# A change to a kernel

A Trainium2 kernel in raw Bass. Each change is traced through the code before it is run; then its result is given, and at the end why.

## The inputs

From the reference program:

~~~python
D_MODEL = 1024
BATCH = 1
SEQ = 512
DEPTH = 2
HEAD_DIM = 64
RET_HEADS = 4
RET_DK = 64
RET_DV = 128
DIL_HEADS = 4
SB_HEADS = 4
MIX_WIDTH = RET_HEADS * RET_DV + DIL_HEADS * HEAD_DIM + SB_HEADS * HEAD_DIM
IN_SIZES = (RET_HEADS * RET_DK, RET_HEADS * RET_DK, RET_HEADS * RET_DV, RET_HEADS * RET_DV,
            DIL_HEADS * HEAD_DIM, DIL_HEADS * HEAD_DIM, DIL_HEADS * HEAD_DIM,
            SB_HEADS * HEAD_DIM, SB_HEADS * HEAD_DIM, SB_HEADS * HEAD_DIM)
IN_WIDTH = sum(IN_SIZES)
D_FF = 2816
BLOCK = 128
RET_CHUNK = 128
WINDOWS = (128, 512, 2048)
DILATIONS = (1, 4, 16)
ROPE_THETA = 10000.0
ALPHA = (2.0 * DEPTH) ** 0.25
BETA = (8.0 * DEPTH) ** -0.25
LN_EPS = 1e-5
GN_EPS = 1e-6
FFN_RES = 0.5
N_MOD = 9
ROT_DIM = HEAD_DIM // 4
ROPE_THETA_2 = 500000.0
A_HEADS = (D_MODEL // 2) // (2 * HEAD_DIM)
B_HEADS = (D_MODEL // 2) // HEAD_DIM
KV_LORA = D_MODEL // 4
IDX_HEADS = 4
IDX_DIM = 64
TOPK_MAX = 256
QBLOCK = 128
C_WIDTH = D_MODEL // 2
CONV_W = 3
def setup_inputs(seed=0):
    out = dict(first_inputs(seed))
    for name, value in second_inputs(seed + 1).items():
        if name != "x":
            out[name + "_2"] = value
    return out
def setup_inputs(seed=0):
    import zlib
    import numpy as np
    out = dict(_drawn_inputs(seed))
    spreads = {}
    factors = {'g_xattn_2': 8.0,
     'g_mem_2': 5.845,
     'gq_x_2': 8.0,
     'gk_x_2': 8.0,
     'lam_q1_2': 6.734,
     'lam_q2_2': 6.533,
     'g_kv_b_2': 5.274,
     'gq_b_2': 8.0,
     'gk_b_2': 8.0,
     'g_kidx_2': 3.614,
     'pool_scale_2': 3.533}
    for name, (base, spread) in spreads.items():
        noise = np.random.default_rng([zlib.crc32(name.encode()), seed]).standard_normal(out[name].shape)
        drawn = base * np.exp(spread * noise) if base else spread * noise
        out[name] = __import__('jax').numpy.asarray(drawn.astype(out[name].dtype))
    for name, factor in factors.items():
        out[name] = (out[name] * factor).astype(out[name].dtype)
    return out
~~~

## The kernel

This version passes the check below. Parts that the changes do not touch are left out, as marked.

~~~python
from contextlib import ExitStack
import numpy as np
import concourse.bass as bass
from concourse import mybir
F32 = mybir.dt.float32
F32R = mybir.dt.float32r
I32 = mybir.dt.int32
ALU = mybir.AluOpType
ACT = mybir.ActivationFunctionType
AXX = mybir.AxisListType.X
P = 128
S = 512
D = 1024
NT = D // P
# ... lines 15 to 26 left out
NS = 3
NW = 2
VEC = {}
def _vec_layout():
    at = 0
    for name, n in (("c", 8), ("b_ada", 144), ("ln_gain", 48), ("ln_bias", 48), ("g_mix", 16),
# ... lines 33 to 39 stand in the diff
NVEC = _vec_layout()
class Use:
    def __init__(self, i, after):
        self.i, self.after = i, after
class Ring:
    def __init__(self, ids):
        self.ids, self.after, self.busy, self.n = list(ids), {}, set(), 0
    def spare(self):
        return len(self.ids) - len(self.busy)
    def take(self, among=None):
        for _ in self.ids:
            i = self.ids[self.n % len(self.ids)]
            self.n += 1
            if i not in self.busy and (among is None or i in among):
                self.busy.add(i)
                return Use(i, self.after.get(i))
        assert False, "no buffer is free"
    def free(self, use, *events):
        self.busy.discard(use.i)
        self.after[use.i] = list(events)
class Chunk:
    def __init__(self, j, ws):
        self.j, self.ws = j, ws
class Norm:
    def __init__(self, sid, s, free):
        self.sid, self.s, self.free, self.acc = sid, s, free, None
class Plan:
    def __init__(self, stream):
        self.steps = []
        self.stream, self.order = stream, []
        self.banks, self.held = Ring(range(6)), Ring((6, 7))
        self.tmp, self.small, self.yr = Ring(range(6)), Ring(range(8)), Ring(range(2))
        self.taken = self.nsplit = self.nw = 0
# ... lines 73 to 78 left out
        self.pid = self.hv = self.av = self.nid = 0
        self.xv = [0] * NT
        self.hfree = self.rbfree = None
        self.whole()
    def add(self, step, *args):
        self.steps.append((step, args))
# ... lines 85 to 87 left out
    def issue(self, j):
        if self.stream and j < len(self.stream):
            self.add("issue", j, *self.stream[j][:2], self.staged.get(j - NS))
    def split(self, j):
        ws = self.nw % NW
        self.nw += 1
        self.place[j] = ws
        self.add("split", j, ws, self.stream[j][0], self.wfree[ws])
        self.staged[j] = [("w.lo", j)] + ([("uv", j)] if self.stream[j][3] else [])
        self.issue(j + NS)
        return j, ws, self.stream[j][0]
# ... lines 99 to 106 left out
    def take(self, name, idx, raw=False, ada=True, late=False):
        j = self.taken
        self.taken += 1
        self.order.append((name, idx, raw, late))
        if raw:
            return Chunk(j, None)
        if self.stream:
            assert self.stream[j] == (name, idx, raw, late)
            done = 0
            for i in range(j, min(len(self.stream), j + NS)):
                if self.stream[i][2]:
                    continue
                done += i > j
                if done > NW - 1:
                    break
                if i >= self.nsplit:
                    self.add("low", *self.split(i))
                    self.nsplit = i + 1
        self.due += self.rate if ada else 0
        if self.due >= 1:
            self.due -= 1
            self.ada()
        return Chunk(j, self.place.get(j, 0))
    def release(self, ch, event):
        self.age += 1
        if self.age == 2:
            self.ada_flush()
        self.wfree[ch.ws] = event
    def ada(self):
# ... lines 136 to 141 left out
        ch = self.take("w_ada", l * 36 + c, True)
        if self.ada_acc is None:
            self.ada_acc = self.tmp.take(range(6))
        acc, q = self.ada_acc, self.tmp.take()
# ... lines 146 to 149 left out
        if c % 2:
            self.ada_acc, self.ada_wait, self.age = None, (l, c, acc), 0
    def ada_flush(self):
        if self.ada_wait:
            self.ada_mod(*self.ada_wait)
        self.ada_wait = None
    def ada_mod(self, l, c, acc):
        b = self.banks.take()
        self.add("ada_sum", l, c, acc, b)
# ... lines 159 to 188 stand in the diff
        if self.ada_wait and (l, which * 4 + 3) >= (self.ada_wait[0], self.ada_wait[1] - 1):
            self.ada_flush()
    def feat(self, ch, kt, nc, t, x, ver, n=S, m=P, off=None):
        b = self.banks.take()
        self.pid += 1
        for k in range(0, kt, 4):
# ... lines 195 to 198 left out
    def feat2(self, ch, kt, x, ver, eager=False, n=S, order=None):
# ... lines 200 to 204 left out
    def begin(self, ch, kt, n, x, ver, order=None, wide=(P, P)):
        bs = [self.banks.take(), self.banks.take()]
        self.pid += 2
        return ch, self.pid - 1, kt, n, bs, x, ver, list(order or range(kt)), wide
# ... lines 209 to 214 left out
    def toks(self, ch, kt, nc, tiles, x, ver, c0=0, n=None):
# ... lines 216 to 219 left out
            self.add("mmt", self.pid, ch, kt, nc, i, tiles, c0, n, b, x, ver)
# ... lines 221 to 223 left out
    def upd(self, n, b, pid, gate=None):
# ... lines 225 to 251 left out
    def late(self, norm, names, wide=(P, P), total=None):
        sid, s, out = norm.sid, norm.s, []
        su, uv, var = self.small.take(), self.held.take(), self.held.take()
        def part(which, ch, pid, kt, n, bs, x, ver, ks, wide, i0, i1):
            self.add("mm2", pid, ch, kt, n, bs, x, ver, ks, wide, i0, i1, (sid, s, uv, which))
            self.tick()
# ... lines 258 to 267 left out
        low = self.ahead()
        one = self.begin(self.take(*names[0], ada=False, late=True), 8, S, "g", sid, wide=wide)
# ... lines 270 to 280 left out
        for n, after in ((1, ("ln.fold", sid, 8)), (5, ("ln.fold", sid, 9)), (6, ("ln.fold", sid, 7))):
# ... lines 282 to 290 left out
        low = self.ahead()
        two = self.begin(self.take(*names[1], ada=False, late=True), 8, S, "g", sid)
# ... lines 293 to 307 left out
        low = self.ahead()
# ... lines 309 to 315 left out
        self.xv = [v + 1 for v in self.xv]
# ... lines 317 to 326 left out
        for q, _ in total:
# ... lines 328 to 336 left out
    def squares(self, sid, acc):
        return [(acc[0], ("xs", sid, NT - 3)), (acc[1], ("xq", sid, NT - 2)), (acc[2], ("xq", sid, NT - 1))]
    def to_h(self, n0=0, n1=NT):
        qs = {}
        for n in range(n0, n1 + 1):
            if n < n1:
                qs[n] = self.tmp.take()
# ... lines 344 to 357 stand in the diff
        self.add("gate", l, which, w, s)
        return s, ("gate", l, which)
    def scaled(self, sid, s, hv, xv, total):
# ... lines 361 to 368 left out
    def rms_norm(self, name, l, total, meanwhile=None):
        rid, low = self.new(), None
        st, y = self.held.take(), self.yr.take()
        self.add("rms_a", rid, total, st, y)
        for q, _ in total:
# ... lines 374 to 377 left out
        else:
            low = self.ahead()
        b, qs = self.banks.take(), []
# ... lines 381 to 389 left out
    def ffn(self, kind, names, l, groups, gate, mean, norm=None, nxt=None, root=None, raw=None):
        total, after, rb = (self.new(), []), None, []
        if root:
            self.active.append(self.root(root, rb))
        afree = [None, None]
        for gi, (g0, G) in enumerate(groups):
            self.av += 1
            av, a = self.av, gi % 2
            for mi in range(G // 2):
                idx, first = l * names["n_up"] + g0 // 2 + mi, gi == 0 and mi == 0
                qs = []
                if first and norm:
                    one, two, afree[1] = self.late(norm, ((names["gate"], idx), (names["up"], idx)))
                    for (q, pid, su, col), (r, pid2, *_) in zip(one, two):
                        self.add("act_late", pid, q, su, col)
                        self.add("glu_late", pid, q, pid2, r, su, col + 2)
                        self.tmp.free(r, ("glu", pid2))
# ... lines 407 to 412 stand in the diff
                    q = self.tmp.take()
                    if kind == "swiglu":
# ... lines 415 to 462 left out
    def project_out(self, name, idx0, kt, nc, x, ver, gate, mean, order=None, nxt=None, raw=None):
        total, done, per = (self.new(), []), [], nc // P
        after = self.norm(*nxt) if nxt else None
# ... lines 466 to 489 left out
        for _ in range(self.burst):
# ... lines 491 to 622 left out
        one, two, free = self.late(norm, (("w_in", l * 12 + 9), ("w_in", l * 12 + 10)))
# ... lines 624 to 628 left out
        hv = self.hv
# ... lines 630 to 658 left out
        order = (6, 7, 0, 1, 2, 3, 4, 5)
        for i, n in enumerate(order[:6]):
            self.add("m_part", l, n, i % 2, self.hv, self.hfree)
        self.tmp.ids = [i for i in self.tmp.ids if i not in extra]
        gate = self.gate(l, 5, 1.0)
# ... lines 664 to 667 left out
    def attend(self, kind, l, h, i, n, cell, last, free=None):
# ... lines 669 to 694 left out
        for _ in range(24):
# ... lines 696 to 734 left out
        def proj(idx, key, t0, col, stat=True, eager=False):
# ... lines 736 to 788 left out
        one, two, free = self.late(norm, (("w_kiwi", 0), ("w_in_e", 7)), (P, 4), total)
        hv, ew = self.hv, self.small.take()
# ... lines 791 to 796 left out
        for (key, t), (q, pid, su, col) in zip((("ki", 0), ("wi", 0), ("qi", 0), ("qi", 1)), one + two):
# ... lines 798 to 841 left out
        small = self.small.take()
# ... lines 843 to 919 left out
        ch = self.take("w_kv_up", 0)
# ... lines 921 to 976 left out
        self.tmp.ids = [i for i in self.tmp.ids if i not in extra]
        self.reserve, self.depth = 0, 6
    def odd_mixer(self, total):
        hv, rb = self.hv, []
# ... lines 981 to 1028 left out
        self.tmp.ids = [i for i in self.tmp.ids if i not in extra]
    def cross(self, l, name):
# ... lines 1031 to 1080 left out
        def tiles_of(ch, x, ver, X, n0, n, eager=False):
# ... lines 1082 to 1089 left out
        def kproj(c):
            sq, _ = tiles_of(self.take("wkv_x", l * 4 + c), "m", l, "kx", 2 * c, 256)
            later.append(head_norm("kx", [2 * c, 2 * c + 1], sq))
        def vproj(c, ch=None):
# ... lines 1094 to 1109 left out
        taken = []
# ... lines 1111 to 1128 left out
        self.burst, self.depth = 1, 6
        self.small.free(sg, ("hn", l, "qx", 3))
# ... lines 1131 to 1139 stand in the diff
        for l in range(2):
            self.rate = (0.86, 0.72)[l]
            norm = self.ffn("swiglu", ffn1, l, FFN_GROUPS, [2, None], "ln", norm, (l, 0, (l, 3, 4)))
# ... lines 1143 to 1161 left out
        self.at, self.sems = {}, None
class Dry:
    def then_inc(self, *a):
        return self
    def take(self, *a, **k):
        return self
# ... lines 1168 to 1170 left out
class Engine:
# ... lines 1172 to 1174 left out
    def wait_ge(self, *events):
        for event in events:
            if event is None or not self.live:
                continue
            if isinstance(event, list):
                self.wait_ge(*event)
                continue
            sem, n = self.book.at[event]
            if self.seen.get(sem, 0) < n:
                self.seen[sem] = n
                self.i.wait_ge(self.book.sems[sem], n)
    def up(self, sem, *event, by=1):
        self.n[sem] = self.n.get(sem, 0) + by
        assert not self.live or self.book.at[event] == (sem, self.n[sem]), event
# ... lines 1189 to 1200 stand in the diff
    def mul(out, lhs, rhs, start=True, stop=True):
        return pe.matmul(out, lhs, rhs, start=start, stop=stop, skip_group_check=True)
    def mul3(out, ah, al, bh, bl, start, stop):
        mul(out, ah, bh, start, False)
        mul(out, ah, bl, False, False)
        return mul(out, al, bh, False, stop)
    def stat(b, col, step, src, rhs, start, stop, n=1, tiles=4):
# ... lines 1208 to 1224 left out
    def mm(pid, ch, kt, nc, a, M, N, b, x, ver, k0, k1):
# ... lines 1226 to 1236 left out
    def mm2(pid, ch, kt, N, bs, x, ver, ks, wide, i0, i1, uv=None):
# ... lines 1238 to 1252 left out
    def weight_sums(ch, k, wide, start, stop, sid, s, b, which):
        w = m.STAGE[:, ch.j % NS, 0:NT * sum(wide)].rearrange("p (k n) -> p k n", k=NT)
        if start:
            e.wait_ge(("ln.c", sid, 3), ("uv.out", sid, 0) if which else b.after)
# ... lines 1257 to 1261 left out
    def mmt(pid, ch, kt, nc, i, tiles, c0, n, b, x, ver):
# ... lines 1263 to 1268 left out
        for k in range(kt):
            e.wait_ge((x[0] + ".lo", ver, k))
            xh, xl = m.parted(x, k)
            ins = mul3(out, xh[:, i * P:(i + 1) * P], xl[:, i * P:(i + 1) * P], wh[:, k, c0:c0 + n],
# ... lines 1273 to 1287 stand in the diff
    def ln_mean(sid, acc, mean):
        e.wait_ge(("xs", sid, NT - 1), mean.after)
        mul(m.bank(mean), m.col1024.to_broadcast([P, P]), m.tmp(acc)).then_inc(*e.up("pe_norm", "ln.mean", sid))
    def ln_var(sid, sq, var):
# ... lines 1292 to 1308 left out
    def rms_b(rid, name, l, y, b, qs, xv, hfree, hv, low_of):
# ... lines 1310 to 1381 left out
        for q, key, t, col in pend:
# ... lines 1383 to 1437 left out
    def po_mm(g, b, hv):
        e.wait_ge(("wp", 0), ("wp", 1), ("po.lo", g), b.after)
        ins = mul3(m.bank(b), m.WP[:, 0, g * P:(g + 1) * P], m.WP[:, 1, g * P:(g + 1) * P], m.PH[:, :], m.PL[:, :], True, True)
        ins.then_inc(*e.up("pe_proj", "po.mm", g))
    def xm_stat(l, q, b):
        e.wait_ge(("xm.s", l, 7), b.after)
        stat(m.bank(b), 0, 1, m.tmp(q), m.col1024, True, True, tiles=2).then_inc(*e.up("pe_norm", "xm.st", l))
    def xm_spread(l, y, b):
        e.wait_ge(("rs", "xm%d" % l), b.after)
        spread(m.bank(b), m.y(y), range(2)).then_inc(*e.up("pe_norm", "xm.sp", l))
# ... lines 1448 to 1453 left out
    def hn_out(l, X, heads, i, y, b, sg):
        e.wait_ge(("rs", "hn%d%s%d" % (l, X, heads[0])), b.after)
# ... lines 1456 to 1462 stand in the diff
        pos_mm=pos_mm, lam=lam, e_stat=e_stat, g_turn=g_turn, g_scale=g_scale, e_rope=e_rope, e_wi_turn=e_wi_turn,
        ix_score=ix_score, ea_score=ea_score, ea_turn=ea_turn, ea_av=ea_av, ck_stat=ck_stat, ck_scale=ck_scale,
        an_stat=an_stat, an_out=an_out, po_mm=po_mm, xm_stat=xm_stat, xm_spread=xm_spread, hn_stat=hn_stat, hn_out=hn_out))
def run(plan, program):
    for step, args in plan.steps:
        if step in program:
            program[step](*args)
def scalar(e, m, plan):
    act = e.i
    def copy(out, src):
        return act.activation(out, src, ACT.Copy)
    def begin():
        e.wait_ge(("vec",))
        act.activation(m.COND[:, :], m.vec("c", 0, 8), ACT.Silu).then_inc(*e.up("act_misc", "cond"))
    def split(j, ws, name, wfree):
# ... lines 1478 to 1491 stand in the diff
        e.wait_ge(("proj", pid), q.after)
        act.activation(m.tmp(q), m.bank(b), ACT.Silu).then_inc(*e.up("act_ffn", "act", pid))
    def hg(name, l, n, v, free, hv):
        e.wait_ge(xe(n, v), free)
        act.activation(m.HH[:, n, :], m.XR[:, n, :], ACT.Identity, scale=m.vec(name, l * 8 + n)).then_inc(
            *e.up("act_h", "h.hi", hv, n))
    def root(rid, y, b, free):
        e.wait_ge(("rms.rs", rid), free)
        act.activation(m.R2, m.bank(b), ACT.Square).then_inc(*e.up("act_root", "rb2", rid))
        copy(m.RB, m.bank(b)).then_inc(*e.up("act_root", "rb", rid))
    def a_part(av, a, k, q, src, free):
        e.wait_ge(src, free)
        copy(m.AH[a][:, k, :], m.tmp(q)).then_inc(*e.up("act_part", "a.hi", av, k))
    def xsq(sid, n, v, acc, q):
        e.wait_ge(xe(n, v), q.after)
        act.activation(m.tmp(q), m.XR[:, n, :], ACT.Square).then_inc(*e.up("act_sq", "xq", sid, n))
    def xg(sid, s, n, v, free):
# ... lines 1509 to 1511 left out
    def ln_sub(sid, xv, mean, sq):
# ... lines 1513 to 1518 left out
    def ln_h(sid, rs, s, hfree, hv, qs, n0, n1):
# ... lines 1520 to 1531 left out
        act.activation(m.tmp(q), m.tmp(q), ACT.Silu, bias=m.small(su)[:, 4 + col:5 + col]).then_inc(*e.up("act_ffn", "act", pid))
# ... lines 1533 to 1537 left out
    def rms_b(rid, name, l, y, b, qs, xv, hfree, hv, low_of):
# ... lines 1539 to 1661 left out
    def o_part(n, hv, hfree):
        e.wait_ge(("o.p", 0, n), hfree)
        copy(m.HH[:, n, :], m.t["gc"][:, n, :]).then_inc(*e.up("act_h", "r.hi", hv, n))
# ... lines 1665 to 1667 left out
    def xm_part(l, k, b, q):
        e.wait_ge(("xm.q", l, k))
        copy(m.MH[:, k, :], m.tmp(q)[:, 0:256]).then_inc(*e.up("act_part", "m.hi", l, k))
    def x_copy(l, X, h, n, pid, b, q):
        e.wait_ge(("proj", pid))
        copy(m.t[X][:, h, :], m.bank(b)[:, 0:n]).then_inc(*e.up("act_evict", "x.p", l, X, h))
        e.wait_ge(q.after)
        act.activation(m.tmp(q)[:, 0:n], m.bank(b)[:, 0:n], ACT.Square).then_inc(*e.up("act_sq", "x.sq", l, X, h))
    def x_vcopy(l, c, pid, b):
        e.wait_ge(("proj", pid))
# ... lines 1678 to 1684 stand in the diff
        ea_av=ea_av, ck_part=ck_part, e_vb=e_vb, an_sq=an_sq, an_out=an_out, o_wp=o_wp, po_mean=po_mean,
        po_mm=po_mm, o_part=o_part, xm_sq=xm_sq, xm_part=xm_part, x_copy=x_copy, x_vcopy=x_vcopy))
def vector(e, m, plan):
# ... lines 1688 to 1714 left out
    def h_low(hv, n, src):
        e.wait_ge(("h.hi", hv, n))
        dve.tensor_tensor(m.HL[:, n, :], src, m.HH[:, n, :].bitcast(F32), ALU.subtract).then_inc(
            *e.up("dve_h", "h.lo", hv, n))
    def low(j, ws, name, quarters=range(4)):
# ... lines 1720 to 1722 left out
        ins = dve.tensor_tensor(m.WL[:, ws, a:z], m.STAGE[:, j % NS, a:z], m.WH[:, ws, a:z].bitcast(F32), ALU.subtract)
# ... lines 1724 to 1727 left out
    def ada_rows(l, c, j, acc, q):
        w = (m.WA[:, c, :] if j is None else m.STAGE[:, j % NS, :]).rearrange("p (k n) -> p k n", k=8)
        sums = m.tmp(acc)[:, c % 2 * 256:c % 2 * 256 + 256], m.tmp(q)[:, 0:256]
        e.wait_ge(("wa", c) if j is None else ("w.land", j), ("cond",), acc.after, q.after)
        for k in range(8):
# ... lines 1733 to 1735 left out
            else:
                e.wait_ge(("ada.k", l, c, k - 2))
                ins = dve.scalar_tensor_tensor(dst, w[:, k, :], cond, dst, ALU.mult, ALU.add)
            ins.then_inc(*e.up("dve_ada", "ada.k", l, c, k))
        e.wait_ge(("ada.k", l, c, 7))
        dve.tensor_tensor(sums[0], sums[0], sums[1], ALU.add).then_inc(*e.up("dve_ada", "ada", l, c))
    def ada_bias(l, c, n, b):
        at = l * 72 + 2 * c
# ... lines 1744 to 1762 stand in the diff
        dve.tensor_scalar(m.small(s)[:, 0:8], g, w, w, ALU.mult, ALU.add).then_inc(*e.up("dve_mod", "gate", l, which))
    def upd(n, v, b, pid, gate):
        x = m.XR[:, n, :]
        e.wait_ge(("proj", pid), xe(n, v - 1))
        if gate:
            e.wait_ge(gate[1])
# ... lines 1769 to 1772 left out
    def ln_coef2(sid, l, idx, name, s):
# ... lines 1774 to 1776 left out
        dve.tensor_tensor(A, gain, g, ALU.mult).then_inc(*e.up("dve_mod", "ln.c", sid, 1))
        dve.tensor_tensor(B, beta, g, ALU.mult).then_inc(*e.up("dve_mod", "ln.c", sid, 3))
        dve.tensor_copy(AG, gain).then_inc(*e.up("dve_mod", "ln.c", sid, 4))
        dve.tensor_copy(AB, beta).then_inc(*e.up("dve_mod", "ln.c", sid, 5))
    def ln_coef(sid, l, idx, nxt, s):
        gain, beta = m.vec("ln_gain", l * 24 + idx * 8, 8), m.vec("ln_bias", l * 24 + idx * 8, 8)
        A, B, AG, AB = (m.small(s)[:, 8 * i:8 * i + 8] for i in range(4))
        sh, sc = (m.MOD[:, nxt[0] * 72 + 8 * w:nxt[0] * 72 + 8 * w + 8] for w in nxt[1:])
        e.wait_ge(mod_events(nxt[0], nxt[2]), s.after)
        dve.tensor_scalar(AG, sc, 1.0, None, ALU.add).then_inc(*e.up("dve_mod", "ln.c", sid, 0))
        e.wait_ge(("ln.c", sid, 0))
        dve.tensor_tensor(A, gain, AG, ALU.mult).then_inc(*e.up("dve_mod", "ln.c", sid, 1))
        dve.tensor_tensor(AB, beta, AG, ALU.mult).then_inc(*e.up("dve_mod", "ln.c", sid, 2))
        e.wait_ge(("ln.c", sid, 2), mod_events(nxt[0], nxt[1]))
        dve.tensor_tensor(B, AB, sh, ALU.add).then_inc(*e.up("dve_mod", "ln.c", sid, 3))
        e.wait_ge(("ln.c", sid, 3))
        dve.tensor_scalar(AG, gain, ALPHA, None, ALU.mult).then_inc(*e.up("dve_mod", "ln.c", sid, 4))
        dve.tensor_scalar(AB, beta, ALPHA, None, ALU.mult).then_inc(*e.up("dve_mod", "ln.c", sid, 5))
    def xg(sid, s, n, v, free):
# ... lines 1796 to 1798 left out
    def ln_sub(sid, xv, mean, sq):
# ... lines 1800 to 1814 left out
        for t, rows in enumerate(wide):
# ... lines 1816 to 2004 left out
        rows = 4 if key == "wi" else P
# ... lines 2006 to 2019 left out
        ins = dve.tensor_tensor(v[:, :, 0:own], src, w, ALU.add)
# ... lines 2021 to 2115 left out
        dst, by = ((gc, gc), (gc, m.R2), (m.t["u"][:, n, 2:S + 2], gc), (m.t["z"][:, n, 16:S + 16], m.RB))[part]
# ... lines 2117 to 2121 left out
    def cv(n, k, rb):
        acc, u, w = m.t["gc"][:, n, :], m.t["u"][:, n, :], m.vec("conv_w", 4 * k + n) if k < 3 else None
# ... lines 2124 to 2156 left out
    def x_gain(l, s):
        e.wait_ge(s.after)
        dve.tensor_scalar(m.small(s)[:, 0:1], m.vec("gq_x", l), 128.0 ** -0.5, None, ALU.mult).then_inc(
# ... lines 2160 to 2162 left out
    def xm_part(l, k, b, q):
        e.wait_ge(("xm.sp", l), q.after)
# ... lines 2165 to 2169 left out
    def hn_out(l, X, heads, i, y, b, sg):
        h = heads[i]
        x, n = m.t[X][:, h, :], m.width(X)
        e.wait_ge(("hn.sp", l, X, h), ("x.p", l, X, h), ("x.gain", l))
        gain = m.small(sg)[:, 0:1] if X == "qx" else m.vec("gk_x", l)
# ... lines 2175 to 2181 stand in the diff
        at_score=at_score, at_norm=at_norm, at_av=at_av, pos_cast=pos_cast, pos_angle=pos_angle, pos_turn=pos_turn, lam=lam,
        e_begin=e_begin, e_root=e_root, e_late=e_late, e_stat=e_stat, g_rs=g_rs, g_turn=g_turn, g_scale=g_scale, e_rope=e_rope, e_wi_turn=e_wi_turn,
# ... lines 2184 to 2186 left out
def gpsimd(e, m, plan):
    pool = e.i
    def h_low(hv, n, src):
# ... lines 2190 to 2199 stand in the diff
            pool.tensor_tensor(m.tmp(acc), m.XR[:, 0, :], m.XR[:, 1, :], ALU.add).then_inc(*e.up("pool_sum", "xs", sid, n))
        else:
            e.wait_ge(xe(n, v), ("xs", sid, n - 1))
            pool.tensor_tensor(m.tmp(acc), m.tmp(acc), m.XR[:, n, :], ALU.add).then_inc(*e.up("pool_sum", "xs", sid, n))
    def xsq(sid, n, v, acc, q):
        if 0 < n < NT - 2:
            e.wait_ge(("xq", sid, n), ("xs", sid, n - 1) if n > 1 else ("xq", sid, 0))
            pool.tensor_tensor(m.tmp(acc), m.tmp(acc), m.tmp(q), ALU.add).then_inc(*e.up("pool_sum", "xs", sid, n))
    def ln_sub(sid, xv, mean, sq):
        for n, a, b, after in ((1, 1, 0, ("ln.sq", sid, 1)), (3, 3, 2, ("ln.sq", sid, 3)), (8, 3, 1, ("ln.fold", sid, 3))):
            e.wait_ge(after)
            pool.tensor_tensor(m.tmp(sq[a]), m.tmp(sq[a]), m.tmp(sq[b]), ALU.add).then_inc(*e.up("pool_sum", "ln.fold", sid, n))
    def ln_h(sid, rs, s, hfree, hv, qs, n0, n1):
# ... lines 2213 to 2215 left out
    def rms_b(rid, name, l, y, b, qs, xv, hfree, hv, low_of):
        for n in range(1, NT, 2):
            h_low(hv, n, m.tmp(qs[n]))
    def a_part(av, a, k, q, src, free):
# ... lines 2220 to 2249 left out
    def o_begin(hv):
        e.wait_ge([("h.lo", hv, n) for n in range(NT)])
        for i, part in enumerate((m.t["u"][:, :, 0:2], m.t["z"][:, :, 0:16], m.t["sa"][:, 0:16], m.t["sb"][:, 0:16])):
            pool.memset(part, 0.0).then_inc(*e.up("pool_o", "zero", i))
    def po_mean(g, wd, i, q):
        e.wait_ge(("po.hi", g))
        pool.tensor_tensor(m.PL[:, :], m.tmp(q), m.PH[:, :].bitcast(F32), ALU.subtract).then_inc(*e.up("pool_o", "po.lo", g))
    def xm_sq(l, k, acc, q):
        if k:
            a = m.tmp(acc)[:, 0:256]
            e.wait_ge(("xm.sq", l, k), ("xm.s", l, k - 1) if k > 1 else None)
            pool.tensor_tensor(a, a, m.tmp(q)[:, 0:256], ALU.add).then_inc(*e.up("pool_sum", "xm.s", l, k))
    def xm_part(l, k, b, q):
        e.wait_ge(("m.hi", l, k))
# ... lines 2264 to 2286 stand in the diff
        sp.dma_start(m.C[:, 1024:1024 + m.c2n], m.dram["c2"]).then_inc(*e.up("c2", "c2", by=16))
    def pos_load(hv):
        e.wait_ge([("h.lo", hv, n) for n in range(NT)])
        sp.dma_start(m.POSI, m.dram["positions"]).then_inc(*e.up("misc", "pos", by=16))
    def x_begin(l, x, hv):
        e.wait_ge([(x + ".lo", hv, n) for n in range(NT)])
        sp.dma_start(m.t["mt"][:, :, :], m.dram["memT"]).then_inc(*e.up("mem", "mem", l, by=16))
    def store(xv):
        for n in range(NT):
# ... lines 2296 to 2302 stand in the diff
    RESIDUAL, BIG, END = 26496, 163712, 229344
    def __init__(self, nc, ctx, dram, out, tables):
        self.nc, self.ctx, self.dram, self.out = nc, ctx, dram, out
        (cc, self.ccw), (c1, self.c1w), (c2, self.c2w) = tables
        self.c2n = c2.shape[1]
# ... lines 2308 to 2313 stand in the diff
        self.NY, at = self.put("ny", [P, 2, 64], at)
        self.NV, at = self.put("nv", [P, 64], at)
        self.NA, at = self.put("na", [P, 64], at)
        self.NU, at = self.put("nu", [P, 64], at, I32)
        self.LAM, at = self.put("lam", [P, 1], at)
        self.NG = self.NU[:, :].bitcast(F32)
        assert at <= self.RESIDUAL
        at = self.RESIDUAL
        self.XR, at = self.put("xr", [P, NT, S], at)
        self.HH, at = self.put("hh", [P, NT, S], at, F32R)
        self.HL, at = self.put("hl", [P, NT, S], at, F32R)
        self.STAGE, at = self.put("stage", [P, NS, 2048], at)
        self.WH, at = self.put("wh", [P, NW, 2048], at, F32R)
        self.WL, at = self.put("wl", [P, NW, 2048], at, F32R)
        self.TMP, at = self.put("tmp", [P, 6, S], at)
        self.C, at = self.put("c", [P, c1.shape[1]], at)
# ... lines 2330 to 2345 left out
    def put(self, name, shape, at, dt=F32):
        n, at = 4, (at + 31) // 32 * 32
# ... lines 2348 to 2350 left out
        return self.nc.alloc_sbuf_tensor_at("s_" + name, shape, dt, offset=at), at + n
# ... lines 2352 to 2359 stand in the diff
            self.perm1 = ap
        elif k == "perm2":
            self.perm2 = ap
        elif k == "causal":
# ... lines 2364 to 2380 left out
    def spare(self, key, n, at):
        t, _ = self.put(key, [P, n, S], at)
# ... lines 2383 to 2385 left out
        self.WA, _ = self.put("wa", [P, 8, 2048], self.BIG)
    def feed_forward(self):
        at = self.BIG
# ... lines 2389 to 2393 left out
        at = self.parts(("sq", [2, S]), ("sk", [2, S]), ("sv", [4, 256]), ("rq", [2, S]), ("rk", [2, S]), ("nk", [2, 1280]),
                        ("rv", [4, S]), ("rg", [4, S]), ("dq", [2, S]), ("dk", [2, S]), ("dv", [4, 256]))
# ... lines 2396 to 2416 left out
    def bank(self, use):
        return self.PS[use.i][:, :]
    def tmp(self, use):
        return self.extra[use.i] if use.i in self.extra else self.TMP[:, use.i, :]
    def small(self, use):
        return self.SM[:, use.i, :]
# ... lines 2423 to 2426 left out
    def vec(self, name, i=0, n=1):
        at = VEC[name][0] + i
        return self.VEC[:, at:at + n]
# ... lines 2430 to 2466 left out
    def q_of(self, u):
        kind, l, h, i = u
# ... lines 2469 to 2472 left out
    def k_of(self, u, n):
        kind, l, h, i = u
# ... lines 2475 to 2478 left out
    def v_of(self, u, j):
        kind, l, h, i = u
# ... lines 2481 to 2483 left out
    def o_of(self, u, o):
        kind, l, h, i = u
# ... lines 2486 to 2489 left out
    def q_ready(self, u):
        kind, l, h, i = u
# ... lines 2492 to 2496 left out
    def v_ready(self, u):
        kind, l, h, i = u
        if kind == "x":
            return [("vx", l, 0), ("vx", l, 1)]
        if kind == "dil":
            return [("m.v", l, "dv", 0, 2)]
        return [("vb", j) for j in range(4)]
def consts():
    f = np.float32
# ... lines 2506 to 2512 stand in the diff
        for a in range(0, P, 64):
# ... lines 2514 to 2530 left out
    col = np.zeros((P, 1), f)
# ... lines 2532 to 2583 left out
def _cols(v):
    return v.reshape(-1, P).T
def kernel(**inputs):
# ... lines 2587 to 2602 left out
    order = [e[:, 0:1024], e[:, 1536:2048], e[:, 2048:2560], e[:, 1024:1536]]
# ... lines 2604 to 2620 left out
    two = lambda v: np.concatenate([v, v])[:, None]
    lam = np.zeros((P, 4), np.float32)
    for i, n in enumerate(("lam_q1_2", "lam_q2_2", "lam_k1_2", "lam_k2_2")):
        lam[0:64, i] = a[n][0]
    arr["vecs"] = np.ascontiguousarray(np.concatenate([
        _cols(a["c"][0]), _cols(a["b_ada"].reshape(-1)), _cols(a["ln_gain"].reshape(-1)),
        _cols(a["ln_bias"].reshape(-1)), _cols(a["g_mix_2"].reshape(-1)), _cols(a["g_xattn_2"].reshape(-1)),
        _cols(a["g_mem_2"].reshape(-1)), _cols(a["g_mlp_2"].reshape(-1)), _cols(a["gq_x_2"].reshape(-1)),
# ... lines 2629 to 2635 stand in the diff
    dram = {}
    for name, v in arr.items():
        dram[name] = nc.dram_tensor(f"in_{name}", v.shape, _mybir.dt.from_np(v.dtype), kind="ExternalInput").ap()
    out = nc.dram_tensor("out_0", (P, NT, S), F32, kind="ExternalOutput").ap()
    build(nc, dram, out, tables)
# ... lines 2641 to 2643 left out
~~~

## The check

Each version is built for the chip and then run in the instruction-level simulator with its race detector on. The run must end, and the outputs must be finite and agree with the reference within bounds. A version can fail by a data race, a semaphore race, a deadlock, NaN or inf, wrong values, a read of memory that it has not written, or a refusal by the build. The simulator fills memory that was never written with NaN and refuses most reads of bytes that still belong to an earlier tile. The race detector takes semaphore waits and drains, with what follows from them, as order. Queue order serves between TensorE's matmuls and transposes, except in the row-tile case below; on another engine it does not order a compute instruction's write after an earlier compute instruction's read, whatever the distance. It also counts as data races, when nothing orders them, two engines on one PSUM bank and 32-partition quadrant, reads included; two matmuls from different row tiles of one tiling mode into one bank and quadrant; and two Pool instructions in which different Q7 cores both read or both write the same 16 partitions, the cores being counted from each operand's start partition. A wait on an engine's compute instruction covers its earlier compute instructions. Most reads of SBUF or PSUM bytes last written under another tensor's name are refused, padding included.

## Change 1, to the kernel above

~~~diff
--- before.py
+++ after.py
@@ -33,7 +33,7 @@
                     ("g_xattn", 16), ("g_mem", 16), ("g_mlp", 16), ("gq_x", 2), ("gk_x", 2),
                     ("gq_a", 1), ("gk_a", 1), ("gq_b", 1), ("gk_b", 1), ("g_kidx", 1),
                     ("g_sub_a", 1), ("g_kv_b", 2), ("conv_w", 12), ("pool_scale", 4),
-                    ("lam", 4)):
+                    ("lam", 4), ("one", 1)):
         VEC[name] = (at, n)
         at += n
     return at
@@ -159,30 +159,59 @@
         self.tmp.free(acc, ("ada.sum", l, c - 1))
         self.add("ada_bias", l, c - 1, 2, b)
         self.banks.free(b, ("mod", l, c - 1))
-    def ada_first(self):
+    def opening(self, gate, up):
         self.add("begin")
-        for j in range(NS):
-            self.issue(j)
+        for p in range(4):
+            self.add("wa_load", p + 4)
+            self.add("wa_load", p)
+            self.add("x_load", p)
+            if p == 0:
+                self.issue(0)
+                self.issue(1)
+        self.issue(2)
         self.add("begin_c1")
-        rows = []
-        for c in (2, 3, 6, 7):
-            if c % 2 == 0:
-                acc = self.tmp.take()
-            q = self.tmp.take()
-            self.add("ada_rows", 0, c, None, acc, q)
-            self.tmp.free(q, ("ada", 0, c))
-            if c % 2:
-                rows.append((0, c, acc))
-        for c in (0, 1, 4, 5):
-            b = self.banks.take()
-            self.add("ada_pe", c, b)
-            self.add("ada_bias", 0, c, 1, b)
-            self.banks.free(b, ("mod", 0, c))
-        for r in rows:
-            self.ada_mod(*r)
-        if self.stream:
-            self.add("low", *self.split(0))
-            self.nsplit = 1
+        self.order += [(*gate, False, False), (*up, False, False)]
+        self.taken = self.nsplit = 2
+        chunks, runs, s = [], [], self.small.take()
+        self.hv += 1
+        for j in range(2):
+            chunks.append(Chunk(j, j))
+            runs.append(self.begin(chunks[j], 8, S, "h", self.hv))
+        def part(i, k):
+            ch, pid, kt, n, bs, x, ver, ks, wide = runs[i]
+            self.add("mm2", pid, ch, kt, n, bs, x, ver, ks, wide, k, k + 1)
+        for p in range(4):
+            b, row, acc, q = self.banks.take(), self.tmp.take(), self.tmp.take(), self.tmp.take()
+            self.add("ada_rows", 0, p + 4, None, acc, q)
+            self.tmp.free(q, ("ada", 0, p + 4))
+            if p < 2 and self.stream:
+                part_of = self.split(p)
+            self.add("ada_row", p, b, row)
+            if p < 2 and self.stream:
+                self.add("low", *part_of)
+            if p:
+                part(1, 2 * p - 2)
+            self.add("ada_turn", p, b, row)
+            self.tmp.free(row, ("ada.sum", 0, p))
+            self.add("ada_col", p + 4, acc, b)
+            self.tmp.free(acc, ("ada.sum", 0, p + 4))
+            self.add("mod_pair", p, b, s)
+            self.banks.free(b, ("mod", 0, p + 4))
+            qs = [self.tmp.take(), self.tmp.take()]
+            self.add("mod_h", p, s, self.hv, qs)
+            for n in range(2):
+                self.xv[2 * p + n] += 1
+                self.tmp.free(qs[n], ("h.lo", self.hv, 2 * p + n))
+            if p:
+                part(1, 2 * p - 1)
+            part(0, 2 * p)
+            part(0, 2 * p + 1)
+        self.release(chunks[0], ("proj", runs[0][1] + 1))
+        part(1, 6)
+        part(1, 7)
+        self.release(chunks[1], ("proj", runs[1][1] + 1))
+        self.small.free(s, ("h.lo", self.hv, 6), ("h.lo", self.hv, 7))
+        return [[(r[4][t], r[1] + t) for t in range(2)] for r in runs]
     def modded(self, l, which):
         if self.fill and (l, which * 4 + 3) >= self.fill[0]:
             assert False, "the modulation is late"
@@ -344,14 +373,6 @@
             if n > n0:
                 self.tmp.free(qs[n - 1], ("h.lo", self.hv, n - 1))
         return qs
-    def modulate_first(self):
-        self.modded(0, 1)
-        s = self.small.take()
-        self.hv += 1
-        self.add("mod_first", s, self.hv, self.to_h())
-        for n in range(NT):
-            self.xv[n] += 1
-        self.small.free(s, ("h.lo", self.hv, NT - 1))
     def gate(self, l, which, w):
         self.modded(l, which)
         s = self.small.take()
@@ -407,6 +428,17 @@
                         self.add("a_part", av, a, col, q, ("glu", pid2), afree[a])
                         self.tmp.free(q, ("a.lo", av, col))
                     self.small.free(su, ("glu", pid2), ("act", pid))
+                    continue
+                if first and kind == "swiglu":
+                    one, two = self.opening((names["gate"], idx), (names["up"], idx))
+                    for (b, pid), (b2, pid2), col in zip(one, two, range(2)):
+                        q = self.tmp.take()
+                        self.add("act", pid, b, q)
+                        self.banks.free(b, ("act", pid))
+                        self.add("glu", pid2, pid, b2, q)
+                        self.banks.free(b2, ("glu", pid2))
+                        self.add("a_part", av, a, col, q, ("glu", pid2), afree[a])
+                        self.tmp.free(q, ("a.lo", av, col))
                     continue
                 ch = self.take(names["gate" if kind == "swiglu" else "up"], idx, ada=gi + mi > (1 if norm else 0))
                 for t, (b, pid) in enumerate(self.feat2(ch, 8, "h", self.hv, first)):
@@ -1131,9 +1163,7 @@
         self.tmp.ids = [i for i in self.tmp.ids if i not in extra]
         return self.project_out("wo_x", l * 2, 4, 512, "o", l, None, "rms", raw=("g_mlp", l))
     def whole(self):
-        self.ada_first()
         self.fill = [(0, c) for c in range(8, 36)] + [(1, c) for c in range(36)]
-        self.modulate_first()
         ffn1 = {"gate": "ffn1_w_gate", "up": "ffn1_w_up", "down": ["ffn1_down0", "ffn1_down1", "ffn1_down2"], "n_up": 11}
         ffn2 = {"gate": "ffn2_w_gate", "up": "ffn2_w_up", "down": ["ffn2_down0", "ffn2_down1", "ffn2_down2"], "n_up": 11}
         norm = None
@@ -1189,12 +1219,8 @@
         self.book.at[event] = (sem, self.n[sem])
         return (self.book.sems[sem], by) if self.live else (None, by)
 def xe(n, v):
-    return ("x", n, v) if v else ("x.load",)
+    return ("x", n, v) if v else ("x.load", n // 2)
 def mod_events(l, which):
-    if l == 0 and which == 0:
-        return [("mod", 0, 0), ("mod", 0, 1), ("mod", 0, 2)]
-    if l == 0 and which == 1:
-        return [("mod", 0, 4), ("mod", 0, 5), ("mod", 0, 6)]
     return [("mod", l, 4 * which), ("mod", l, 4 * which + 2)]
 def tensor(e, m, plan):
     pe = e.i
@@ -1273,15 +1299,24 @@
                        wl[:, k, c0:c0 + n], k == 0, k == kt - 1)
         if i == tiles[-1]:
             ins.then_inc(*e.up("pe_proj", "proj", pid))
-    def ada_pe(c, b):
+    def ada_row(c, b, q):
         e.wait_ge(("wa", c), ("cond",), b.after)
+        for k in range(8):
+            ins = mul(m.bank(b)[0:1, 0:256], m.COND[:, k:k + 1], m.WA[:, c, k * 256:k * 256 + 256], k == 0, k == 7)
+        ins.then_inc(*e.up("pe_ada", "ada.row", c))
+    def ada_turn(c, b, q):
+        e.wait_ge(("row", c), ("vec",))
         for j in range(2):
-            for k in range(8):
-                ins = mul(m.bank(b)[:, j:j + 1], m.WA[:, c, k * 256 + j * P:k * 256 + j * P + P],
-                          m.COND[:, k:k + 1], k == 0, k == 7)
+            ins = mul(m.bank(b)[:, 256 + j:257 + j], m.tmp(q)[0:1, j * P:(j + 1) * P], m.one[0:1, :])
+        ins.then_inc(*e.up("pe_ada", "ada.sum", 0, c))
+    def ada_col(c, acc, b):
+        e.wait_ge(("ada", 0, c))
+        for j in range(2):
+            at = c % 2 * 256 + j * P
+            ins = mul(m.bank(b)[:, 258 + j:259 + j], m.tmp(acc)[:, at:at + P], m.one)
         ins.then_inc(*e.up("pe_ada", "ada.sum", 0, c))
     def ada_sum(l, c, acc, b):
-        e.wait_ge(("ada", l, c - 1), ("ada", l, c), ("cc",), b.after)
+        e.wait_ge(("ada", l, c - 1), ("ada", l, c), ("vec",), b.after)
         for j in range(4):
             ins = mul(m.bank(b)[:, j:j + 1], m.tmp(acc)[:, j * P:(j + 1) * P], m.one)
         ins.then_inc(*e.up("pe_ada", "ada.sum", l, c - 1))
@@ -1456,7 +1491,7 @@
         spread(m.bank(b), m.y(y), [2 * j + i for j in range(m.width(X) // P)]).then_inc(
             *e.up("pe_norm", "hn.sp", l, X, heads[i]))
     run(plan, dict(
-        mm=mm, mm2=mm2, mmt=mmt, ada_pe=ada_pe, ada_sum=ada_sum, ln_mean=ln_mean, ln_var=ln_var,
+        mm=mm, mm2=mm2, mmt=mmt, ada_row=ada_row, ada_turn=ada_turn, ada_col=ada_col, ada_sum=ada_sum, ln_mean=ln_mean, ln_var=ln_var,
         ln_spread=ln_spread, rms_a=rms_a, rms_b=rms_b, root=root, m_rope=m_rope, sb_z=sb_z, sb_sum=sb_sum,
         sb_av=sb_av, ret_s=ret_s, ret_av=ret_av, ret_mean=ret_mean,
         ret_sub=ret_sub, ret_var=ret_var, ret_out=ret_out, at_score=at_score, at_turn=at_turn, at_av=at_av,
@@ -1478,14 +1513,17 @@
         n = m.wide(name)
         e.wait_ge(("w.land", j), wfree)
         copy(m.WH[:, ws, 0:n], m.STAGE[:, j % NS, 0:n]).then_inc(*e.up("act_w", "w.hi", j))
-    def mod_first(s, hv, qs):
-        sh, _ = m.MOD[:, 0:8], None
-        e.wait_ge(("mod1",))
-        for n in range(NT):
-            e.wait_ge(("x.load",), qs[n].after)
-            act.activation(m.tmp(qs[n]), m.XR[:, n, :], ACT.Identity, bias=sh[:, n:n + 1],
+    def ada_row(c, b, q):
+        e.wait_ge(("ada.row", c), q.after)
+        copy(m.tmp(q)[0:1, 0:256], m.bank(b)[0:1, 0:256]).then_inc(*e.up("act_misc", "row", c))
+    def mod_h(p, s, hv, qs):
+        sh = m.MOD[:, 0:8]
+        e.wait_ge(("mod1", p), ("x.load", p))
+        for n in (2 * p, 2 * p + 1):
+            e.wait_ge(qs[n % 2].after)
+            act.activation(m.tmp(qs[n % 2]), m.XR[:, n, :], ACT.Identity, bias=sh[:, n:n + 1],
                            scale=m.small(s)[:, n:n + 1]).then_inc(*e.up("act_h", "h.q", hv, n))
-        for n in range(NT):
+        for n in (2 * p, 2 * p + 1):
             e.wait_ge(("h.hi", hv, n), ("h.q", hv, n))
             act.activation(m.XR[:, n, :], m.XR[:, n, :], ACT.Copy, scale=ALPHA).then_inc(*e.up("act_x", "x", n, 1))
     def act_(pid, b, q):
@@ -1678,7 +1716,7 @@
         copy(m.t["vx"][:, :, 256 * c:256 * c + 256], m.bank(b).rearrange("p (a n) -> p a n", a=2)).then_inc(
             *e.up("act_evict", "vx", l, c))
     run(plan, dict(
-        begin=begin, split=split, mod_first=mod_first, act=act_, a_part=a_part, xsq=xsq, xg=xg, ln_sub=ln_sub,
+        begin=begin, split=split, ada_row=ada_row, mod_h=mod_h, act=act_, a_part=a_part, xsq=xsq, xg=xg, ln_sub=ln_sub,
         late_copy=late_copy, ln_h=ln_h, act_late=act_late, hg=hg, root=root, ln_x=ln_x, rms_b=rms_b, m_copy=m_copy, m_tcopy=m_tcopy, m_gate=m_gate, sb_z=sb_z, sb_sum=sb_sum, sb_av=sb_av,
         ret_av=ret_av, ret_sub=ret_sub, m_part=m_part, at_score=at_score, at_turn=at_turn, at_av=at_av, pos_sin=pos_sin,
         lam=lam, e_copy=e_copy, e_sq=e_sq, e_tcopy=e_tcopy, ix_score=ix_score, ea_score=ea_score, ea_turn=ea_turn,
@@ -1744,19 +1782,22 @@
         e.wait_ge(("ada.sum", l, c), ("vec",))
         dve.tensor_tensor(m.MOD[:, at:at + 2 * n], m.bank(b)[:, 0:2 * n], m.vec("b_ada", at, 2 * n), ALU.add).then_inc(
             *e.up("dve_mod", "mod", l, c))
-    def mod_first(s, hv, qs):
-        sc, sh, one = m.MOD[:, 8:16], m.MOD[:, 0:8], m.small(s)
-        e.wait_ge(mod_events(0, 1), mod_events(0, 0), s.after)
-        dve.tensor_scalar(one[:, 0:8], sc, 1.0, None, ALU.add).then_inc(*e.up("dve_mod", "mod1"))
-        e.wait_ge(("mod1",))
-        for n in range(NT + 1):
-            if n < NT:
-                e.wait_ge(("x.load",))
-                dve.tensor_scalar(m.HH[:, n, :], m.XR[:, n, :], one[:, n:n + 1], sh[:, n:n + 1], ALU.mult, ALU.add).then_inc(
-                    *e.up("dve_hh", "h.hi", hv, n))
-            if n and (n - 1) % 2:
-                e.wait_ge(("h.q", hv, n - 1))
-                h_low(hv, n - 1, m.tmp(qs[n - 1]))
+    def mod_pair(p, b, s):
+        for c, at in ((p, 256), (p + 4, 258)):
+            e.wait_ge(("ada.sum", 0, c))
+            dve.tensor_tensor(m.MOD[:, 2 * c:2 * c + 2], m.bank(b)[:, at:at + 2], m.vec("b_ada", 2 * c, 2), ALU.add).then_inc(
+                *e.up("dve_mod", "mod", 0, c))
+        e.wait_ge(("mod", 0, p + 4), s.after)
+        dve.tensor_scalar(m.small(s)[:, 2 * p:2 * p + 2], m.MOD[:, 8 + 2 * p:10 + 2 * p], 1.0, None, ALU.add).then_inc(
+            *e.up("dve_mod", "mod1", p))
+    def mod_h(p, s, hv, qs):
+        sh, one = m.MOD[:, 0:8], m.small(s)
+        e.wait_ge(("mod1", p), ("x.load", p))
+        for n in (2 * p, 2 * p + 1):
+            dve.tensor_scalar(m.HH[:, n, :], m.XR[:, n, :], one[:, n:n + 1], sh[:, n:n + 1], ALU.mult, ALU.add).then_inc(
+                *e.up("dve_hh", "h.hi", hv, n))
+        e.wait_ge(("h.q", hv, n))
+        h_low(hv, n, m.tmp(qs[1]))
     def gate(l, which, w, s):
         g = m.MOD[:, l * 72 + which * 8:l * 72 + which * 8 + 8]
         e.wait_ge(mod_events(l, which), s.after)
@@ -2175,7 +2216,7 @@
         dve.scalar_tensor_tensor(x, x, gain, m.bank(b)[:, 0:n], ALU.mult, ALU.mult).then_inc(
             *e.up("dve_hn", "hn", l, X, h))
     run(plan, dict(
-        low=low, ada_rows=ada_rows, ada_bias=ada_bias, mod_first=mod_first, gate=gate, upd=upd,
+        low=low, ada_rows=ada_rows, ada_bias=ada_bias, mod_pair=mod_pair, mod_h=mod_h, gate=gate, upd=upd,
         ln_coef=ln_coef, ln_coef2=ln_coef2, xg=xg, ln_sub=ln_sub, ln_root=ln_root, uv_out=uv_out, late=late, ln_h=ln_h, glu_late=glu_late,
         m_late=m_late, rms_a=rms_a, rms_b=rms_b, hg=hg, relu2=relu2, glu=glu, m_rope=m_rope, sb_keep=sb_keep,
         sb_sum=sb_sum, ret_s=ret_s, ret_y=ret_y, ret_sub=ret_sub, ret_rs=ret_rs, ret_out=ret_out, m_part=m_part,
@@ -2190,10 +2231,9 @@
         e.wait_ge(("h.hi", hv, n))
         pool.tensor_tensor(m.HL[:, n, :], src, m.HH[:, n, :].bitcast(F32), ALU.subtract).then_inc(
             *e.up("pool_h", "h.lo", hv, n))
-    def mod_first(s, hv, qs):
-        for n in range(0, NT, 2):
-            e.wait_ge(("h.q", hv, n))
-            h_low(hv, n, m.tmp(qs[n]))
+    def mod_h(p, s, hv, qs):
+        e.wait_ge(("h.q", hv, 2 * p))
+        h_low(hv, 2 * p, m.tmp(qs[0]))
     def xsum(sid, n, v, v0, acc):
         if n == 1:
             e.wait_ge(xe(0, v0), xe(1, v), acc.after)
@@ -2264,23 +2304,24 @@
         pool.tensor_tensor(m.ML[:, k, :], m.tmp(q)[:, 0:256], m.MH[:, k, :].bitcast(F32), ALU.subtract).then_inc(
             *e.up("pool_a", "m.lo", l, k))
     run(plan, dict(
-        mod_first=mod_first, xsum=xsum, xsq=xsq, ln_sub=ln_sub, ln_h=ln_h, rms_b=rms_b,
+        mod_h=mod_h, xsum=xsum, xsq=xsq, ln_sub=ln_sub, ln_h=ln_h, rms_b=rms_b,
         a_part=a_part, m_rope=m_rope, sb_keep=sb_keep, sb_mask=sb_mask, ret_out=ret_out, m_part=m_part, e_rope=e_rope,
         an_out=an_out, o_begin=o_begin, po_mean=po_mean, xm_sq=xm_sq, xm_part=xm_part))
 def sync(e, m, plan):
     sp = e.i
     def begin():
         sp.dma_start(m.VEC[:, :], m.dram["vecs"]).then_inc(*e.up("vec", "vec", by=16))
-        for c in (0, 2, 1, 3, 4, 6, 5, 7):
-            sp.dma_start(m.WA[:, c, :], m.dram["w_ada"][c]).then_inc(*e.up("wa%d" % c, "wa", c, by=16))
-            if c == 3:
-                sp.dma_start(m.CC[:, :], m.dram["cc"]).then_inc(*e.up("cc", "cc", by=16))
-        sp.dma_start(m.XR[:, :, :], m.dram["xT"]).then_inc(*e.up("x", "x.load", by=16))
+    def wa_load(c):
+        sp.dma_start(m.WA[:, c, :], m.dram["w_ada"][c]).then_inc(*e.up("wa%d" % c, "wa", c, by=16))
+    def x_load(p):
+        sp.dma_start(m.XR[:, 2 * p:2 * p + 2, :], m.dram["xT"][:, 2 * p:2 * p + 2, :]).then_inc(
+            *e.up("x%d" % p, "x.load", p, by=16))
     def issue(j, name, idx, before):
         n = m.wide(name)
         e.wait_ge(before)
         sp.dma_start(m.STAGE[:, j % NS, 0:n], m.dram[name][idx]).then_inc(*e.up("st%d" % (j % NS), "w.land", j, by=16))
     def begin_c1():
+        sp.dma_start(m.CC[:, :], m.dram["cc"]).then_inc(*e.up("cc", "cc", by=16))
         sp.dma_start(m.C[:, :], m.dram["c1"]).then_inc(*e.up("c1", "c1", by=16))
     def c2_load(hv):
         e.wait_ge([("h.lo", hv, n) for n in range(NT)])
@@ -2296,7 +2337,7 @@
             e.wait_ge(xe(n, xv[n]))
             sp.dma_start(m.out[:, n, :], m.XR[:, n, :]).then_inc(*e.up("out", "out", n, by=16))
         e.wait_ge(("out", NT - 1))
-    run(plan, dict(begin=begin, issue=issue, begin_c1=begin_c1, c2_load=c2_load, pos_load=pos_load, x_begin=x_begin,
+    run(plan, dict(begin=begin, wa_load=wa_load, x_load=x_load, issue=issue, begin_c1=begin_c1, c2_load=c2_load, pos_load=pos_load, x_begin=x_begin,
                    store=store))
 class Mem:
     CONSTS = 16512
@@ -2308,6 +2349,7 @@
         self.PS = [ctx.enter_context(nc.psum_tensor("ps%d" % i, [P, S], F32)) for i in range(8)]
         self.CC, at = self.put("cc", [P, cc.shape[1]], self.CONSTS)
         self.VEC, at = self.put("vec", [P, NVEC], at)
+        self.one = self.vec("one")
         self.MOD, at = self.put("mod", [P, 144], at)
         self.COND, at = self.put("cond", [P, 8], at)
         self.SM, at = self.put("sm", [P, 8, 32], at)
@@ -2352,8 +2394,6 @@
     def const(self, k, ap):
         if k == "ident":
             self.ident = ap
-        elif k == "one":
-            self.one = ap
         elif k == "later":
             self.later = ap
         elif k == "perm1":
@@ -2506,7 +2546,6 @@
     i = np.arange(P)
     cc = {}
     cc["ident"] = np.eye(P, dtype=f)
-    cc["one"] = np.ones((P, 1), f)
     cc["later"] = (i[:, None] > i[None, :]).astype(f)
     def perm(half, width):
         m = np.zeros((P, P), f)
@@ -2629,7 +2668,7 @@
         _cols(a["gk_x_2"].reshape(-1)), two(a["gq_a_2"][0]), two(a["gk_a_2"][0]), two(a["gq_b_2"][0]),
         two(a["gk_b_2"][0]), two(a["g_kidx_2"][0]), _cols(a["g_sub_a_2"].reshape(-1)),
         _cols(a["g_kv_b_2"].reshape(-1)), _cols(a["conv_w_2"].reshape(-1)),
-        _cols(a["pool_scale_2"].reshape(-1)), lam], 1))
+        _cols(a["pool_scale_2"].reshape(-1)), lam, np.ones((P, 1), np.float32)], 1))
     tables = consts()
     arr["cc"], arr["c1"], arr["c2"] = (t[0] for t in tables)
     nc = _bacc.Bacc("TRN2", target_bir_lowering=False, num_devices=1)
~~~

### Trace

**Step 1. The hunks in order.**
- `VEC`: adds `("one", 1)` after `lam`.
- `ada_first` and `modulate_first` go; `opening` comes. It touches `wa_load`, `x_load`, `issue`, the six-bank ring, `tmp`, one `small` and two `begin` runs.
- `ffn`: the first swiglu pair goes through `opening`, then `act`, `glu`, `a_part`.
- `whole`: two calls removed.
- `xe` and `mod_events`: `x.load` is split in four; the layer 0 special cases go.
- Tensor: `ada_row`, `ada_turn` and `ada_col` replace `ada_pe`; `ada_sum` waits on `vec` instead of `cc`.
- Scalar: `ada_row` (bank to `tmp` row) and `mod_h`.
- Vector: `mod_pair` and `mod_h`. Pool: `mod_h`.
- Sync: single loads; `cc` moves to `begin_c1`.
- `Mem`, `consts`, host: `one` moves from `CC` to `VEC`.

**Step 2. The constant `one`.** `_vec_layout` puts it after `lam`, and the host concatenates `lam, np.ones((P, 1), ...)` in that order. `CC` loses the key and `VEC` gains one fp32 column, so space is about unchanged. A new reader is `ada_turn`, which waits `("vec",)`; `ada_sum`, a reader before, now does too. `ada_col` follows `ada_turn` on the same engine, whose sequencer has already waited. The bytes are loaded before each read.

**Step 3. Loads and stages.** The sync order is `vec`, `wa 4`, `wa 0`, x pair 0, stage 0, stage 1, `wa 5`, `wa 1`, and so on, then stage 2, `cc`, `c1`. `split(0)` then calls `issue(3)`, which waits `w.lo 0`. That low part needs only stage 0 and the scalar copy, both fed by loads already issued. No cycle shows here. Each `x%d` and `wa%d` semaphore has one load of 16.

**Step 4. Rings.** `begin` twice takes banks 0 to 3. At p = 0, `b` is 4; at p = 1 it is 5; at p = 2 it is 4 again, after `("mod", 0, 4)`. That event follows both DVE reads of that bank, so reuse of a bank across trips is ordered. In `tmp`, at most `row`, `acc` and `q` are out, or two `qs` after those are freed. Six slots suffice.

**Step 5. `ada_row`.** Waits are `("wa", c), ("cond",), b.after`. Eight matmuls with K = 128, M = 1, N = 256 write `m.bank(b)[0:1, 0:256]`, start at k = 0, stop at k = 7. The increment `ada.row` sits on the last. The scalar engine waits it and copies to `tmp(q)[0:1, 0:256]`, raising `row`. The increment is on the producing matmul, and the Trainium skill (PSUM) states that engine-attached updates fire on completion. The copy is ordered after the writes.

**Step 6. `ada_turn`.** It waits `("row", c)` before writing columns 256 and 257 of the same bank, so the scalar read of that bank has ended. The operands are K = 1, M = 128, N = 1. Each column starts its own group, and the row sums are no longer accumulating, so cleared bits do no harm. The increment is `("ada.sum", 0, p)`.

**Step 7. `ada_col` against `mod_pair`.** Question: may the vector engine read bank `b` while TensorE writes it? The plan adds `ada_turn(p, b)`, `ada_col(p + 4, acc, b)`, `mod_pair(p, b, s)`, with one bank. `pe_ada` at p = 0 goes: `ada.row` 1, `ada.sum 0` 2, `ada.sum 4` 3.

The vector loop is `for c, at in ((p, 256), (p + 4, 258))`, each trip with `e.wait_ge(("ada.sum", 0, c))`. The first trip waits `pe_ada >= 2` and reads `m.bank(b)[:, 256:258]`. Only the second trip waits for 3.

TensorE, meanwhile, after `ada_turn` waits `("ada", 0, 4)` and writes `m.bank(b)[:, 258 + j:259 + j]`. `("ada", 0, 4)` is raised by `ada_rows`, which stands on the vector engine before `mod_pair`. It gives an edge from the vector engine to TensorE, but from a point earlier than the first read. Nothing makes `ada_col` wait for that read, and nothing makes that read wait for `ada_col`, since value 2 is enough.

Could `e.seen` already hold 3? The vector engine waits on `pe_ada` at p = 0 in no earlier printed step, so `wait_ge(2)` is the wait that is emitted. The `low` step between waits for stage data, so it delays the read without ordering it against TensorE.

The two accesses are in different columns of one 2 KiB bank: `psum_tensor("ps%d" % i, [P, S], F32)` with S = 512 fills exactly one. Both cover partitions 0 to 127, so all four quadrants are shared. The Trainium skill's page on PSUM says any two engines on one bank and quadrant collide, disjoint columns included, and asks for semaphore guards by bank. So the pair is unordered and conflicting. The trips p = 1, 2, 3 repeat it with values 5 against 6, 8 against 9, 11 against 12.

**Step 8. `mod_h`.** DVE writes `HH` after `mod1 p` and `x.load p`. ACT writes the two `qs` and then scales `XR` in place after `h.hi` and its own `h.q`, so the DVE read of `XR` is over. Pool takes n = 2p and DVE n = 2p + 1 for the low part; both wait `h.q`, and `h_low` waits `h.hi`. `mod1 p` waits `("mod", 0, p + 4)`, on the same semaphore as `("mod", 0, p)`, so both `MOD` pairs have landed. This part is ordered.

**Step 9. `mm2` parts.** `part(0, 2p)` and its partners use banks 0 to 3, away from 4 and 5, so DVE reads of `b` do not meet them. The body's waits on `h.lo` and `w.lo` are in left-out lines.

**Step 10. The dropped `cc` wait.** The old `ada_sum` waited `("cc",)`, which could have covered later readers of `ident` and other `CC` tables on TensorE. Whether those wait for themselves stands in part in left-out lines; this stays open.

**Step 11. Legality.** `ada_row` on ACT reads PSUM and writes SBUF, `mod_pair` has one PSUM tensor input, and Pool touches only SBUF. The matmul operands of `ada_row`, `ada_turn` and `ada_col` are fp32 from SBUF into fp32 PSUM. Nothing printed points to a refusal.

**Step 12. Weighing.** Values, loads and rings come out right in the printed lines. The fault is step 7: the first `mod_pair` read of bank `b` and the `ada_col` writes of the same bank have no order between them, on the first trip and in every later one. With a detector that goes by waits, this does not depend on timing. The `cc` question is only possible, and its first reader comes later. The forecast is a data race through a PSUM bank conflict.

Verdict before the run: it fails with a data race (chance of passing: 6 in 100).

### Result

The version failed with a data race.

~~~text
PsumBankConflict: PSUM bank conflict (core 0): DVE READ(ps4) and the earlier PE WRITE(ps4) both use PSUM bank 4, partitions 0-31, and nothing orders them: the earlier instruction is PE instruction #12 and engine DVE is only synchronized with PE instructions through #10.
Prior Instruction I-131 :  PE Matmult out=[dt.float32@ps4_set+259:[[512, 128], [1, 1]]] in=[dt.float32@s_vec_50_set+344:[[345, 128], [1, 1]], dt.float32@s_tmp_65_set+640:[[3072, 128], [1, 128]]] start_tensor_calc=True stop_tensor_calc=True tile_size=(128, 128) tile_position=(0, 0)  update:S[q_pe_ada]++1
Current Instruction I-20945 : DVE TensorTensor wait:S[q_pe_ada]>=2 out=[dt.float32@s_mod_51_set:[[144, 128], [1, 2]]] in=[dt.float32@ps4_set+256:[[512, 128], [1, 2]], dt.float32@s_vec_50_set+8:[[345, 128], [1, 2]]] op=AluOpType.add  update:S[q_dve_mod]++1
~~~

## Trying a fix

Step 7 found this: DVE's `q_pe_ada>=2` read of `ps4` columns 256-257 meets `ada_col`'s write at 259, PE #12. One wait on `ada_col` before both reads cures every trip. Step 10's dropped `cc` wait is restored beside `vec`: `ln_mean` reads `col1024`, likely in `CC`, with no `cc` wait of its own.

~~~diff
--- before.py
+++ after.py
@@ -1317,5 +1317,5 @@
         ins.then_inc(*e.up("pe_ada", "ada.sum", 0, c))
     def ada_sum(l, c, acc, b):
-        e.wait_ge(("ada", l, c - 1), ("ada", l, c), ("vec",), b.after)
+        e.wait_ge(("ada", l, c - 1), ("ada", l, c), ("vec",), ("cc",), b.after)
         for j in range(4):
             ins = mul(m.bank(b)[:, j:j + 1], m.tmp(acc)[:, j * P:(j + 1) * P], m.one)
@@ -1784,6 +1784,6 @@
             *e.up("dve_mod", "mod", l, c))
     def mod_pair(p, b, s):
+        e.wait_ge(("ada.sum", 0, p + 4))
         for c, at in ((p, 256), (p + 4, 258)):
-            e.wait_ge(("ada.sum", 0, c))
             dve.tensor_tensor(m.MOD[:, 2 * c:2 * c + 2], m.bank(b)[:, at:at + 2], m.vec("b_ada", 2 * c, 2), ALU.add).then_inc(
                 *e.up("dve_mod", "mod", 0, c))
~~~

The wait for `pe_ada` 3, 6, 9 and 12 puts both DVE reads after all four column writes, and `b.after` guards the bank's reuse. No cycle appears: `ada_col` needs only `ada_rows`, which precedes `mod_pair` on DVE. The `cc` load is issued unconditionally in `begin_c1`, so that wait ends. The remaining risk is a second fault in left-out lines, such as another reader that leaned on the old load order; passing is more likely. Chance of passing: 84 in 100.

The patched version passed the check.

The run confirms the moved wait as the cure; the patched version was not run on a chip. The restored `("cc",)` is more order than the message asked for: it rests on a guess at left-out lines, was not tested alone, and makes `ada_sum` wait for the late `cc` load again. "`ada_col` needs only `ada_rows`" is false: it also follows `ada_turn` in TensorE's queue, which waits `("row", c)`; still no cycle.

## Why change 1 failed

The check's text decides: two engines on one PSUM bank and 32-partition quadrant need an order, whatever the columns. Before the change, `ada_pe` took a bank of its own for each `c`, and `ada_bias` waited for its last matmul.

The PSUM page measures TensorE writes against VectorE reads there raising `PSUM_COLLISION`, and colliding readers mostly getting wrong data, less of it for smaller reads, so an overlap on a chip can raise the error and give wrong values.

The trace in hindsight. The forecast was right. Step 7 decided it, with bank 4 from step 4 and the claim that the earlier `ada_rows` edge does not order the read. Recounted, the later trips' pairs 5 and 6, 8 and 9, 11 and 12 also hold. Step 3's "needs only" leaves out that `low` also stands behind `ada_rows` on the vector engine, which waits `("wa", 4)` and `("cond",)`; both come from loads already issued, so its conclusion stands. Step 9 takes its banks from the printed `begin` and leaves the waits of `mm2`, which stand in left-out lines, open. As to step 10's question about the dropped `cc` wait: the failing run stopped at the bank conflict, and the patched version has that wait again.

To carry over. When two results of another engine are packed into one PSUM bank, check that every read is ordered against every write that shares a 32-partition quadrant of that bank with it, by the read waiting for the write or the write for the read. A wait for the read's own columns does not order it against a later write to other columns.
